# A change to a kernel

A Trainium2 kernel in Tile. Each change is traced through the code before it is run; then its result is given, and at the end why.

## The inputs

From the reference program:

~~~python
D_MODEL = 1024
BATCH = 1
SEQ = 512
DEPTH = 2
CTX_LEN = 256
GRID_W = 64
EPS = 1e-6
ROPE_BASE = 10000.0
Q_BLOCK = 128
f32 = jnp.float32
H_A = 4
DH_A = 64
DV_A = 2 * DH_A
A_W = H_A * DV_A
H_B = 4
DH_B = 128
B_W = H_B * DH_B
GDN_CHUNK = 64
CONV_K = 5
H_C = 8
DH_C = 128
WIN_R = 8
WIN_C = 16
MIX_ODD = H_C * DH_C
MIX_EVEN = A_W + B_W
EVEN_IN = 3 * A_W + 4 * B_W + 4 * H_B
EVEN_CUTS = [A_W, 2 * A_W, 3 * A_W, 3 * A_W + 3 * B_W, 3 * A_W + 4 * B_W]
FF_HIDDEN = ((8 * D_MODEL // 3 + 255) // 256) * 256
N_EVEN = (DEPTH + 1) // 2
N_ODD = DEPTH // 2
N_META = 16
MIX_WIDTH = D_MODEL
FOX_WIDTH = MIX_WIDTH // 2
RET_WIDTH = MIX_WIDTH - FOX_WIDTH
FOX_HEAD_DIM = 64
FOX_HEADS = FOX_WIDTH // FOX_HEAD_DIM
RET_HEADS = 4
RET_HEAD_DIM = RET_WIDTH // RET_HEADS
D_FF = -(-8 * D_MODEL // (3 * 256)) * 256
BLOCK_Q = 128
RET_CHUNK = 128
FGATE_BIAS_MEAN = 3.0
RET_LOG_GAMMA = tuple(math.log(1.0 - 2.0 ** (-5 - h)) for h in range(RET_HEADS))
IN_COLS = sum(IN_SIZES)
def setup_inputs(seed=0):
    out = dict(first_inputs(seed))
    for name, value in second_inputs(seed + 1).items():
        if name != "x":
            out[name + "_2"] = value
    return out
def setup_inputs(seed=0):
    import zlib
    import numpy as np
    out = dict(_drawn_inputs(seed))
    spreads = {}
    factors = {'norm_mix': 6.694,
     'norm_ffn': 4.158,
     'diff_qk_gain': 8.0,
     'diff_lambda': 8.0,
     'diff_subln': 37.632,
     'gdn_norm': 8.0,
     'na_qk_gain': 8.0,
     'na_rpb': 64.0,
     'ret_gn_2': 39.976,
     'ffn_norm_2': 8.61,
     'attn_norm_2': 4.536,
     'b_fgate_2': 60.696,
     'final_norm_2': 2.67}
    for name, (base, spread) in spreads.items():
        noise = np.random.default_rng([zlib.crc32(name.encode()), seed]).standard_normal(out[name].shape)
        drawn = base * np.exp(spread * noise) if base else spread * noise
        out[name] = __import__('jax').numpy.asarray(drawn.astype(out[name].dtype))
    for name, factor in factors.items():
        out[name] = (out[name] * factor).astype(out[name].dtype)
    return out
~~~

## The kernel

This version passes the check below. Parts that the changes do not touch are left out, as marked.

~~~python
import math
from contextlib import contextmanager
import numpy as np
import concourse.bacc as bacc
import concourse.bass as bass
import concourse.tile as tile
from concourse import mybir
from concourse.bass_utils import run_bass_kernel_spmd
F32 = mybir.dt.float32
F32R = mybir.dt.float32r
BF16 = mybir.dt.bfloat16
I32 = mybir.dt.int32
AF = mybir.ActivationFunctionType
ALU = mybir.AluOpType
AX = mybir.AxisListType
PSUM = bass.MemoryType.PSUM
P = 128
D = 1024
KT = D // P
T = 512
CTX = 256
TA = T + CTX
META = 16
TB = T + META
EPS = 1e-6
FF = 2816
NFF = FF // P
SLOT = 784
ZONE = 1584
NZONE = 25
LEAD = 3
LATE = 2
UNIT = 8
GRID_W = 64
NEG = -1.0e30
H_A = 4
H_B = 4
H_C = 8
FOX_H = 8
RET_H = 4
RET_LOG_GAMMA = tuple(math.log(1.0 - 2.0 ** (-5 - h)) for h in range(RET_H))
def _fm(w):
    k, n = w.shape
    return np.ascontiguousarray(
        w.reshape(k // P, P, n // P, P).transpose(2, 1, 0, 3)).reshape(n // P, P, k)
def _tm(w):
    k, n = w.shape
    return np.ascontiguousarray(
        w.reshape(2, 4, P, n // 256, 256).transpose(3, 0, 2, 1, 4)).reshape(n // 256, 2, P, 1024)
def _col(v):
    v = np.asarray(v)
    return np.ascontiguousarray(v.reshape(-1, P).T)
def _rows(v):
    v = np.asarray(v).reshape(1, -1)
    return np.ascontiguousarray(np.broadcast_to(v, (P, v.shape[1])))
def _down(w, groups):
    out = []
    for g0, g in groups:
        blk = w[g0 * P:(g0 + g) * P].reshape(g, P, KT, P).transpose(2, 1, 0, 3)
        out.append(np.ascontiguousarray(blk).reshape(-1))
    return np.concatenate(out)
FF_GROUPS = [(0, 8), (8, 7), (15, 7)]
def _headperm(n_heads, dh):
    idx = np.concatenate([np.arange(0, dh, 2), np.arange(1, dh, 2)])
    return np.concatenate([h * dh + idx for h in range(n_heads)])
def _na_tokens():
    tok = np.zeros(T, np.int64)
    for c in range(GRID_W):
        for r in range(T // GRID_W):
            tok[((c + 8) % GRID_W) * 8 + r] = r * GRID_W + c
    return tok
# ... lines 72 to 122 left out
def layout(i):
    g = {k: np.asarray(v) for k, v in i.items()}
    o = dict(_const_tables())
    x = np.concatenate([g["x"][0], g["ctx"][0]], 0)
    o["xin"] = np.ascontiguousarray(x.T.reshape(KT, P, TA).transpose(1, 0, 2))
# ... lines 128 to 181 left out
class K:
    def __init__(self, tc, a, out, ctx):
        self.tc, self.nc, self.a, self.out = tc, tc.nc, a, out
        self.cp = ctx.enter_context(tc.tile_pool(name="const", bufs=1))
# ... lines 186 to 188 left out
        self.zp = ctx.enter_context(tc.tile_pool(name="zones", bufs=1, reuse_waits="tile"))
        self.weights = {kind: [self.keep([P, 1024], kind, dt) for _ in range(n)]
                        for kind, dt, n in (("wraw", F32, 4), ("whi", F32R, 3), ("wlo", F32R, 3))}
        self.wnext = dict(wraw=0, whi=0, wlo=0)
        self.zones = [None] * NZONE
        self.zdt = [None] * NZONE
# ... lines 195 to 204 left out
    def nm(self, s):
        self.uid += 1
        return f"{self.ph}.{s}_{self.uid}"
    def take(self, n, dtype=F32, top=False, low=False, ring=False, pack=None):
# ... lines 209 to 237 left out
        if new:
            self.zones[z] = self.zp.tile([P, ZONE], dtype, tag=f"zone{z}", name=self.nm("zone"))
# ... lines 240 to 243 left out
    def give(self, z, i, u):
        self.clock += 1
        self.used[z, i:i + u] = self.clock
    def view(self, place, n, shape=None):
        z, i, _ = place
        t = self.zones[z][:, i * UNIT:i * UNIT + n]
        if shape is not None:
            t = t[:, :int(np.prod(shape[1:]))]
            if len(shape) == 3:
                t = t.rearrange("p (a b) -> p a b", a=shape[1])
        return t
    def slot(self, name="s", shape=None, dtype=F32, n=None, low=False, top=False, pack=False):
        n = n or self.width
        place = self.take(n, dtype, top, low, pack=name if pack else None)
        t = self.view(place, n, shape)
        self.owner[id(t)] = (place, t, name)
        return t
    def rslot(self, name="r", n=None, pack=False):
        return self.slot(name, dtype=F32R, n=n, pack=pack)
    def free(self, *ts):
        for t in ts:
            if isinstance(t, (list, tuple)):
                self.free(*t)
            else:
                self.give(*self.owner.pop(id(t))[0])
    def ringset(self, spec, fit=True):
        spec = dict(sorted(spec.items(), key=lambda s: -s[1][0]))
        for tag in [t for t in self.rings if fit == "fit" or self.rings[t][0] != spec.get(t)]:
            for place in self.rings.pop(tag)[1]:
                self.give(*place)
        for tag, (cols, n) in spec.items():
            if tag not in self.rings:
                self.rings[tag] = r = [(cols, n), [], 0]
                for _ in range(n):
                    r[1].append(self.take(cols, ring=fit))
    def ring(self, tag, shape=None, dtype=F32):
        r = self.rings[tag]
        place = r[1][r[2] % len(r[1])]
        r[2] += 1
        t = self.view(place, r[0][0], shape)
        return t if dtype == F32 else t.bitcast(dtype)
    def weight(self, kind):
        w = self.weights[kind]
        self.wnext[kind] += 1
        return w[self.wnext[kind] % len(w)]
    def phase(self, sbuf, psum):
        self.close()
        self.ringset(sbuf, "fit" if any(sbuf is s[0] for s in (self.LIN, self.LINA, self.MIX2)) else True)
        self.guard = self.tc.tile_pool(name=self.nm("psum"), bufs=1, space=PSUM, reuse_waits="tile")
        self.pp = self.guard.__enter__()
        self.ptags = psum
    def close(self):
        if self.guard is not None:
            self.guard.__exit__(None, None, None)
        self.guard = None
    def stream(self, st, ph=None):
        self.st = st
        if ph:
            self.ph = ph
    def staged(self, gen):
        self.flush()
        next(gen)
        self.defer = [gen, 0]
    def tick(self):
        if self.defer:
            self.defer[1] += 1
            if self.defer[1] == 2:
                self.flush(1)
            elif self.defer[1] >= 3:
                self.flush(2)
    def flush(self, steps=100):
        if self.defer:
            st, ph = self.st, self.ph
            gen = self.defer[0]
            for _ in range(steps):
                if next(gen, self) is self:
                    self.defer = None
                    break
            self.stream(st, ph)
    @contextmanager
    def later(self, n):
        p = self.tc.cur_priority
        self.tc.cur_priority = p + n
        yield
        self.tc.cur_priority = self.tc.cur_priority - n
    def spill(self, t):
        d = self.tc.dram_tile([P, TA], F32, name=self.nm("spill"))
        d3 = d if len(t.shape) == 2 else d.rearrange("p (t c) -> p t c", t=t.shape[1])
        self.nc.sync.dma_start(d3, t if len(t.shape) == 3 else t[:, :TA])
        self.free(t)
        return d
    def unspill(self, d, shape=None, top=False):
        t = self.slot("back", shape, top=top)
        self.nc.sync.dma_start(t if shape else t[:, :TA], d.rearrange("p (t c) -> p t c", t=6) if shape else d)
        return t
    def tmp(self, name="t", shape=None, dtype=F32):
        return self.ring("t" + self.st, shape, dtype)
    def ps(self, tag=None):
        tag = tag or self.st
        cols, bufs = self.ptags[tag]
        return self.pp.tile([P, cols], F32, tag=tag, name=self.nm(tag), bufs=bufs)
    def tiny(self, n, dtype=F32):
        return self.ring("s" + self.st, None, dtype)[:, :n]
    def keep(self, shape, name, dtype=F32):
        return self.cp.tile(shape, dtype, name=self.nm(name))
    def const(self, key):
        t = self.keep(list(self.a[key].shape), key)
        self.nc.scalar.dma_start(t, self.a[key])
        return t
# ... lines 353 to 387 left out
    def rsqrt_pool(self, x, n, scale, eps):
        nc = self.nc
        h, o = self.tiny(n), self.tiny(n)
        nc.gpsimd.tensor_scalar(h, x, scale, eps, ALU.mult, ALU.add)
        nc.gpsimd.tensor_tensor(o, h, self.mhalf[:, :n], ALU.pow)
        return o
# ... lines 394 to 406 left out
    def summed(self, xs, evict):
        def both(n, i, ps, c0):
            evict(n, i, ps, c0)
            self.stream("L", "norm")
            self.square_sum(i, n, xs[n][:, c0:c0 + ps.shape[1]])
        return both
    def rstd_rows(self, xs, c0, c1, part=None):
        if part is None:
            part = -1
            for k in range(KT):
                self.square_sum(part, k, xs[k][:, c0:c1])
        yield from self.rstd(self.sums[part], c1 - c0)
# ... lines 419 to 433 left out
        psb = self.ps("L")
# ... lines 435 to 440 left out
    def split_shift(self, hi, lo, tm, sh):
        nc = self.nc
        if sh is None:
            nc.scalar.copy(hi, tm)
            nc.vector.tensor_sub(lo, tm, hi.bitcast(F32))
        else:
            nc.scalar.activation(hi, tm, AF.Identity, bias=sh)
            nc.vector.scalar_tensor_tensor(lo, tm, sh, hi.bitcast(F32), ALU.add, ALU.subtract)
    def hn_slots(self, n):
        return tuple([self.rslot("hn", n, True) for _ in range(KT)] for _ in range(2))
    def norm_part(self, xs, c0, c1, hn, g, sh=None, d=0, part=None):
        nc = self.nc
        self.stream("L", "norm")
        yield from self.rstd_rows(xs, c0, c1, part)
        psb = self.psb
        for k in range(KT):
            tm = self.tmp("ntm")[:, :c1 - c0]
            nc.vector.scalar_tensor_tensor(tm, xs[k][:, c0:c1], g[:, k:k + 1], psb, ALU.mult, ALU.mult)
            self.split_shift(hn[0][k][:, c0 - d:c1 - d], hn[1][k][:, c0 - d:c1 - d], tm,
                             None if sh is None else sh[:, k:k + 1])
            yield
            self.stream("L", "norm")
    def fm_group(self, srcs, hi, lo, ks, splits, evicts, ws=None, late=0):
        nc = self.nc
        self.held = []
        ws = ws or [self.piece(src, len(srcs) > 3) for src in srcs]
        nk = len(ks)
        def products(ps, parts, j0, j1, c0, n):
            for j in range(j0, j1):
                wh, wl = parts[j // 4 if len(parts) > 1 else 0]
                c = (j % 4 if len(parts) > 1 else j) * P
                wc = slice(c, c + P)
                for w, x, a, b in ((wh, hi, j == 0, False), (wh, lo, False, False), (wl, hi, False, j == nk - 1)):
                    nc.tensor.matmul(ps[:, :n], w[:, wc], x[ks[j]][:, c0:c0 + n], start=a, stop=b)
# ... lines 475 to 480 left out
                    early.append(self.ps("L"))
                    products(early[-1], parts, 0, nk - late, c0, n)
            for t, (parts, evict) in enumerate(zip(ws, evicts)):
                ps = early[t] if late else self.ps("L")
# ... lines 485 to 488 left out
    def fm_parts(self, srcs, hi, lo, ks, parts, evict, after, keep, late=0):
        st, ph = self.st, self.ph
        held, mine = [], []
# ... lines 492 to 512 left out
    def fm_tile(self, src, hi, lo, ks, splits, evict):
        self.fm_group([src], hi, lo, ks, splits, [evict])
    def tm_chunk(self, src, hi, lo, tiles, evict, cols=None, kfirst=0, w=None):
# ... lines 516 to 518 left out
            def cols(x, k, t):
                return x[k][:, t * P:(t + 1) * P]
        pst = {}
        def step(t, k):
            if k == 0:
                if t == 4:
                    self.flush()
                pst[t] = self.ps("L")
            wh, wl = w[k // 4]
            wc = slice((k % 4) * 256, (k % 4 + 1) * 256)
            for x, ww, a, b in ((hi, wh, k == 0, False), (hi, wl, False, False), (lo, wh, False, k == KT - 1)):
                nc.tensor.matmul(pst[t][:, :256], cols(x, k, t), ww[:, wc], start=a, stop=b)
            if k == KT - 1:
                evict(t, pst[t][:, :256])
                self.tick()
# ... lines 534 to 539 left out
    def split_psum(self, ps, hi, lo, scale=None):
        nc = self.nc
        if scale is None:
            nc.scalar.copy(hi, ps)
            nc.vector.tensor_sub(lo, ps, hi.bitcast(F32))
        else:
            nc.scalar.activation(hi, ps, AF.Copy, scale=scale)
            nc.vector.scalar_tensor_tensor(lo, ps, scale, hi.bitcast(F32), ALU.mult, ALU.subtract)
# ... lines 548 to 561 left out
    def transposes(self, dst, srcs):
        for i, s in enumerate(srcs):
            m = s.shape[0]
            self.nc.tensor.transpose(dst[:, i * P:i * P + m], s, self.ident[:m, :m])
    def ffn(self, layer, hn, splits, halves, evict, after, extra=(), fast=False, rings=None, apart=True, mid=None, last_evict=None):
# ... lines 567 to 573 left out
            def gate(i, ps, c0):
                sils[i] = self.ring("sil")
                nc.scalar.activation(sils[i][:, :ps.shape[1]], ps, AF.Silu)
            def mul(i, ps, c0):
                if i == 0:
                    hid.extend((self.rslot("hh"), self.rslot("hl")))
                    hh.append(hid[0])
                    hl.append(hid[1])
                h, l = hid
                n = ps.shape[1]
                st = sils[i][:, :n]
                nc.vector.tensor_mul(st, ps, st)
                nc.scalar.copy(h[:, c0:c0 + n], st)
                nc.vector.tensor_sub(l[:, c0:c0 + n], st, h[:, c0:c0 + n].bitcast(F32))
# ... lines 588 to 650 left out
    def make_quads(self, hi, lo, h):
        nc = self.nc
        n = 2 * h
        held, first = [], []
        T = {i: ([], []) for i in range(1, 5)}
# ... lines 656 to 688 left out
    def end_quads(self, hi, lo):
        nc = self.nc
        T, h, _, first = self.quads
        for k, t in enumerate(first):
            dh, dl = (x[k][:, h:2 * h] for x in (hi, lo))
            nc.scalar.copy(dh, t[:, :h])
            nc.vector.tensor_sub(dl, t[:, :h], dh.bitcast(F32))
            T[1][0].append(dh)
            T[1][1].append(dl)
        self.free(first)
    def seven(self, ra, rb, hi, lo, quads, h, put):
        nc = self.nc
        T = quads[0]
# ... lines 702 to 706 left out
        def split(src):
            m = src.shape[-1]
            wh, wl = self.weight("whi"), self.weight("wlo")
            nc.scalar.copy(wh[:, :m], src)
            nc.vector.tensor_sub(wl[:, :m], src, wh[:, :m].bitcast(F32))
            return wh, wl
        def product(w, o, x):
            ps = self.ps("L")[:, :h]
            for k in range(4):
                wc = slice(o + k * P, o + (k + 1) * P)
                for ww, xx, st, sp in ((w[0], x[0], k == 0, False), (w[0], x[1], False, False),
                                       (w[1], x[0], False, k == 3)):
                    nc.tensor.matmul(ps, ww[:, wc], xx[k], start=st, stop=sp)
            return ps
        def part(k0, c0):
            return [[x[k][:, c0:c0 + h] for k in range(k0, k0 + 4)] for x in (hi, lo)]
# ... lines 723 to 751 left out
        def put(tile, half, ps, more):
            c = slice(half * h, half * h + h)
            dst = (su if tile else sg)[:, c]
            nc.vector.tensor_add(dst, ps, more)
            if not tile:
                nc.scalar.activation(dst, dst, AF.Silu)
# ... lines 758 to 766 left out
        def enter():
            self.stream("L", "ada")
# ... lines 769 to 814 left out
    def gain_cols(self, l, v, s, norm):
        g = self.keep([P, KT], "gcol")
        self.nc.vector.scalar_tensor_tensor(g, self.mod[l][:, v, s * 8:(s + 1) * 8], 1.0, norm,
                                            ALU.add, ALU.mult)
        return g
# ... lines 820 to 972 left out
    def gdn_gates(self, hi, lo):
# ... lines 974 to 976 left out
        def evict(i, ps, c0):
            nc.vector.tensor_copy(raw[:64, c0:c0 + ps.shape[1]], ps[:64])
# ... lines 979 to 987 left out
        def v(i):
            return c[:, i, :].rearrange("p (t e) -> p t e", e=8)
        B, LA, EG, EGL, GL = v(0), v(1), v(2), v(3), v(4)
# ... lines 991 to 1021 left out
        nc.vector.tensor_mul(v(11), B, EG)
        self.g = dict(B=B, LA=LA, EG=EG, EGL=EGL, GL=GL, BEG=v(11))
    def log1p_exp(self, x, o, e, u, w):
        nc = self.nc
        nc.vector.tensor_scalar(e, x, -1.0, None, ALU.mult)
        nc.vector.tensor_tensor(e, e, x, ALU.min)
        nc.scalar.activation(e, e, AF.Exp)
        nc.vector.tensor_scalar(u, e, 1.0, None, ALU.add)
        nc.scalar.activation(o, u, AF.Ln)
        nc.vector.tensor_scalar(w, u, -1.0, None, ALU.add)
        nc.vector.tensor_sub(e, e, w)
        nc.vector.reciprocal(w, u)
        nc.vector.tensor_mul(e, e, w)
        nc.vector.tensor_add(o, o, e)
# ... lines 1036 to 1043 left out
            def evict(i, ps, c0):
                nc.scalar.copy(raw[:, 2:514] if i == 0 else raw[:, 518:774], ps)
# ... lines 1046 to 1059 left out
        def evict(i, ps, c0):
            nc.scalar.activation(gt[:, c0:c0 + ps.shape[1]], ps, AF.Silu)
        self.fm_tile(self.a["w_gdn"][13 + h], hi, lo, range(KT), self.S0, evict)
        return res, gt
    def six(self, mm, evict):
        for i in range(2):
            ps = self.ps()
            for t in range(3 * i, 3 * i + 3):
                mm(ps[:, (t - 3 * i) * P:(t - 3 * i + 1) * P], t)
            evict(ps[:, :384], 3 * i)
    def sixT(self, src, evict):
        self.six(lambda o, t: self.nc.tensor.transpose(o, src(t), self.ident), evict)
    def into(self, dst):
        return lambda ps, t: self.nc.scalar.copy(dst[:, t:t + 3, :].rearrange("p t c -> p (t c)"), ps)
    def gdn_prep(self, h, qkv):
# ... lines 1075 to 1103 left out
        for d in range(2):
            e = 4 * d + h
            def bc(key):
                return self.g[key][:, :, e:e + 1].to_broadcast(C6)
            rh = self.tmp("grh", C6)
            nc.gpsimd.tensor_mul(rh, self.tri[:, 1 + 2 * d].unsqueeze(1).to_broadcast(C6), bc("LA"))
            E = self.tmp("gE", C6)
# ... lines 1111 to 1116 left out
            L = self.slot("gL", C6)
            nc.vector.tensor_mul(L, E, kk)
            nc.gpsimd.tensor_mul(L, L, bc("B"))
# ... lines 1120 to 1122 left out
            if d:
# ... lines 1124 to 1126 left out
                L = L2
            st.append(dict(L=L, aq=aq, qT=qT, k=k, v=v, e=e, d=d, h=h))
        self.free(kk, qk)
        qd = self.spill(qT)
# ... lines 1131 to 1136 left out
    def gdn_base(self, sts):
# ... lines 1138 to 1158 left out
        for j, s in enumerate(sts):
            X = self.slot("gX", [P, 6, P])
# ... lines 1161 to 1165 left out
    def gdn_solve(self, s, kv):
# ... lines 1167 to 1169 left out
        X, L, d = s["X"], s["L"], s["d"]
        def flat(t, i):
            return t[:, i:i + 3, :].rearrange("p t c -> p (t c)")
        Y = self.slot("gY", C6)
# ... lines 1174 to 1178 left out
        def sub(dst, src):
            return lambda ps, i: nc.vector.tensor_sub(flat(dst, i), flat(src, i), ps)
# ... lines 1181 to 1183 left out
        X = X1
# ... lines 1185 to 1203 left out
        def bc(key):
            return self.g[key][:, :, e:e + 1].to_broadcast(C6)
        bv, kb = self.tmp("gbv", C6), self.tmp("gkb", C6)
        nc.gpsimd.tensor_mul(bv, v, bc("B"))
# ... lines 1208 to 1214 left out
    def gdn_scan(self, sts, gates):
# ... lines 1216 to 1227 left out
        S = {}
# ... lines 1229 to 1286 left out
            def evict(ps, t):
                c = slice(t * P, (t + 3) * P)
                nc.vector.scalar_tensor_tensor(g[:, c], ps, self.gdnn, g[:, c], ALU.mult, ALU.mult)
# ... lines 1290 to 1300 left out
            def evict(t, ps):
                o = ro[t // 3][:, t % 3, :]
                nc.scalar.copy(o, ps)
                sq = self.tmp("nsq")
                nc.gpsimd.tensor_mul(sq[:, :256], o, o)
                nc.vector.tensor_reduce(out=ss[:, 2 * t:2 * t + 2],
                                        in_=sq[:, :256].rearrange("p (m d) -> p m d", d=P),
                                        op=ALU.add, axis=AX.X)
# ... lines 1309 to 1333 left out
    def na_attend(self, c, fms, vv):
# ... lines 1335 to 1337 left out
        for hh in range(2):
# ... lines 1339 to 1341 left out
            nc.scalar.dma_start(bias[:, :768], self.a["nab"][h])
            po = self.ps("Ao")
            for j in range(4):
                kts = [j, (j + 1) % 4, 4, 5]
# ... lines 1346 to 1379 left out
    HS = [(0, 272), (272, 256)]
    def copier(self, s):
        return lambda i, ps, c0: self.nc.scalar.copy(s[:, c0:c0 + ps.shape[1]], ps)
    def hy_tile(self, l, j, hi, lo, evict):
        self.fm_tile(self.a["w_hy"][l, j], hi, lo, range(KT), self.HS, evict)
# ... lines 1385 to 1389 left out
                def evict(i, ps, c0):
                    nc.scalar.activation(o[:, c0:c0 + ps.shape[1]], ps, act)
# ... lines 1392 to 1397 left out
        def put(tile, half, ps, more):
            dst = outs[tile][:, half * h:half * h + h]
            nc.vector.tensor_add(dst, ps, more)
            if acts[tile] != AF.Copy:
                nc.scalar.activation(dst, dst, acts[tile])
# ... lines 1403 to 1437 left out
        nc.tensor.matmul(ps[:META, 32:40], self.tri[:META, 0, :META], y[:META, 32:40], start=True, stop=True)
        nc.tensor.matmul(ps[:, 64:96], self.ones, y[:, 0:32], start=True, stop=True)
        c = self.tiny(40)
        run = self.tiny(8)
        nc.vector.tensor_copy(c[:, 0:8], ps[:, 0:8])
        nc.vector.tensor_copy(run, ps[:, 64:72])
        for t in range(1, 5):
            r = slice(0, P if t < 4 else META)
            nc.vector.tensor_add(c[r, 8 * t:8 * t + 8], run[r], ps[r, 8 * t:8 * t + 8])
            if t < 4:
                nc.vector.tensor_add(run, run, ps[:, 64 + 8 * t:72 + 8 * t])
        pr = self.ps()
        for t in range(4):
            nc.tensor.transpose(pr[:8, t * P:(t + 1) * P], c[:, 8 * t:8 * t + 8], self.ident)
        pq = self.ps()
        nc.tensor.transpose(pq[:8, 0:META], c[:META, 32:40], self.ident[:META, :META])
        rh, rl = self.rslot("hn", pack=True), self.rslot("hn", pack=True)
        for p, a, n in ((pr, 0, T), (pq, T, META)):
            nc.scalar.activation(rh[:8, a:a + n], p[:8, :n], AF.Copy, scale=-8.0)
            nc.vector.scalar_tensor_tensor(rl[:8, a:a + n], p[:8, :n], -8.0, rh[:8, a:a + n].bitcast(F32),
                                           ALU.mult, ALU.subtract)
        return rh, rl
    def fox_tail(self, lhs, fk, vs, rows, mix):
        nc = self.nc
        self.stream("A", "foxt")
        e = self.tmp("fte")
        m = self.tiny(8)
        parts = []
        for i, (c0, n) in enumerate(self.HS):
            ps = self.ps()
            for p in range(4):
                nc.tensor.matmul(ps[32 * p:32 * p + 32, :n], lhs[:, 32 * p:32 * p + 32], fk[p][:, c0:c0 + n],
                                 start=True, stop=True, tile_position=(0, 32 * p))
            pb = self.ps()
            for j, r in enumerate(rows):
                nc.tensor.matmul(pb[:, :n], self.hsel[:8, :], r[:8, c0:c0 + n], start=j == 0, stop=j == 1)
            nc.scalar.copy(e[:, c0:c0 + n], pb[:, :n])
            if i:
                nc.vector.tensor_add(e[:, T:TB], e[:, T:TB], self.tmask)
            nc.vector.tensor_tensor_reduce(out=e[:, c0:c0 + n], in0=ps[:, :n], in1=e[:, c0:c0 + n], scale=0.125,
                                           scalar=-3.0e38 if i == 0 else m[:, 0:1], op0=ALU.add, op1=ALU.max,
                                           accum_out=m[:, i:i + 1])
        nc.vector.tensor_scalar(m[:, 2:3], m[:, 1:2], -1.0, None, ALU.mult)
        nc.scalar.activation(e[:, :TB], e[:, :TB], AF.Exp, bias=m[:, 2:3], accum_out=m[:, 3:4])
        nc.vector.reciprocal(m[:, 4:5], m[:, 3:4])
        nc.vector.tensor_scalar(e[:, :TB], e[:, :TB], m[:, 4:5], None, ALU.mult)
        pt, pz = self.tmp("fpt"), self.ring("tail")
        ps = self.ps()
        self.transposes(ps, [e[:, t * P:(t + 1) * P] for t in range(4)])
        nc.scalar.copy(pt[:, :T], ps)
        ps = self.ps()
        nc.tensor.transpose(ps[:META, :P], e[:, T:TB], self.ident)
        nc.scalar.copy(pz[:META], ps[:META, :P])
        pe = self.ps("Ao")
        for p, (v, vt) in enumerate(vs):
            o = pe[:, p * P:(p + 1) * P]
            for t in range(4):
                nc.tensor.matmul(o, v[:, t * P:(t + 1) * P], pt[:, t * P:(t + 1) * P], start=t == 0, stop=False)
            nc.tensor.matmul(o, vt[:META], pz[:META], start=False, stop=True)
        for h in range(8):
            fs = slice(64 * (h % 2), 64 * (h % 2) + 64)
            c = (h // 2) * P + h * META
            nc.scalar.copy(mix[h // 2][fs, T:TB], pe[fs, c:c + META])
        self.free(fk, [v for v, _ in vs])
    def fox_pair(self, p, fq, fk, v, rows, lhs, f):
        nc = self.nc
        self.stream("A", "fox")
        for r in range(2):
            fs = slice(64 * r, 64 * r + 64)
            nc.gpsimd.tensor_copy(lhs[fs, 32 * p + 16 * r:32 * p + 16 * r + 16], fq[fs, T:TB])
        po = self.ps("Ao")
        cbs = []
        for r in range(2):
            cb = self.ring("cb")
            pb = self.ps()
            sel = self.identr[:8, 2 * p + r:2 * p + r + 1].to_broadcast([8, P])
            for j, rw in enumerate(rows):
                nc.tensor.matmul(pb, sel, rw[:8, 0:T], start=j == 0, stop=j == 1)
            nc.scalar.copy(cb, pb)
            cbs.append(cb)
        for tiles in ((0, 1), (2,), (3,)):
            wide = P * sum(i + 1 for i in tiles)
            off = {i: P if tiles == (0, 1) and i else 0 for i in tiles}
            ss = [self.ps() for _ in range(2)]
            for i in tiles:
                n = (i + 1) * P
                for a, b in ((0, n - P), (n - P, n)):
                    for r in range(2 if b > a else 0):
                        fs = slice(64 * r, 64 * r + 64)
                        nc.tensor.matmul(ss[r][:, off[i] + a:off[i] + b], fq[fs, i * P:n], fk[fs, a:b],
                                         start=True, stop=b < n)
                for r in range(2):
                    nc.tensor.matmul(ss[r][:, off[i] + n - P:off[i] + n], self.identb, self.negm[:, 0],
                                     start=False, stop=True)
            dts = []
            for r in range(2):
                e, m = self.tmp("fe"), self.tiny(10)
                for i in tiles:
                    n = (i + 1) * P
                    o = off[i]
                    si, ei, mi = ss[r][:, o:o + n], e[:, o:o + n], m[:, 5 * (i % 2):5 * (i % 2) + 5]
                    nc.vector.tensor_tensor_reduce(out=ei, in0=si, in1=cbs[r][:, :n], scale=0.125, scalar=-3.0e38,
                                                   op0=ALU.add, op1=ALU.max, accum_out=mi[:, 0:1])
                    nc.vector.tensor_scalar(mi[:, 1:2], mi[:, 0:1], -1.0, None, ALU.mult)
                    nc.scalar.activation(ei, ei, AF.Exp, bias=mi[:, 1:2], accum_out=mi[:, 2:3])
                    nc.vector.reciprocal(mi[:, 3:4], mi[:, 2:3])
                    nc.vector.tensor_scalar(ei, ei, mi[:, 3:4], None, ALU.mult)
                pt, dt = self.ps(), self.tmp("fdt")
                self.transposes(pt, [e[:, c:c + P] for c in range(0, wide, P)])
                nc.scalar.copy(dt[:, :wide], pt[:, :wide])
                dts.append(dt)
            for i in tiles:
                o = off[i]
                for t in range(i + 1):
                    for r in range(2):
                        nc.tensor.matmul(po[64 * r:64 * r + 64, i * P:(i + 1) * P],
                                         v[:, t * P + 64 * r:t * P + 64 * r + 64],
                                         dts[r][:, o + t * P:o + (t + 1) * P], start=t == 0, stop=t == i,
                                         tile_position=(0, 64 * r))
        nc.scalar.copy(f[:, 0:T], po)
    def ret_rotate(self, o):
        nc = self.nc
        n = TB // 2
        for c in (slice(0, n), slice(n, TB)):
            tm = self.tmp("rtm")[:, :n]
            nc.vector.tensor_mul(tm[0:64], o[64:128, c], self.rots[64:128, c])
            nc.vector.tensor_mul(tm[64:128], o[0:64, c], self.rots[0:64, c])
            nc.vector.tensor_mul(o[:, c], o[:, c], self.rotc[:, c])
            nc.gpsimd.tensor_add(o[:, c], o[:, c], tm)
    def ret_head(self, l, h, q, k, v, gate):
        nc = self.nc
        self.stream("B", "ret")
        v, vt = v
        dec = self.ring("dec")
        nc.sync.dma_start(dec, self.a["dec"][:, h * TB:(h + 1) * TB])
        p0, p1, p4 = self.slot("rp"), self.slot("rp"), self.tiny(META)
        pts = []
        for j in range(5):
            w = P if j < 4 else META
            n = TB - j * P
            dst = (p0, p1[:, 0:400], self.slot("rp") if j == 2 else None, None, p4)[j]
            if j == 2:
                p2 = dst
            if j == 3:
                dst = p2[:, 272:416]
            cuts = [(0, 264), (264, 528)] if j == 0 else [(0, n)]
            for a, b in cuts:
                ps = self.ps()
                nc.tensor.matmul(ps[:w, :b - a], k[:, j * P:j * P + w], q[:, j * P + a:j * P + b],
                                 start=True, stop=True)
                nc.vector.tensor_mul(dst[:w, a:b], ps[:w, :b - a], dec[:w, a:b])
            pts.append(dst)
        po = self.ps()
        pz = self.ps()
        def out(i):
            return po[:, i * P:(i + 1) * P] if i < 4 else pz[:META, 0:P]
        for i in range(5):
            m = P if i < 4 else META
            for j in range(i + 1):
                w = P if j < 4 else META
                nc.tensor.matmul(out(i), pts[j][:w, (i - j) * P:(i - j) * P + m], v[:, j * P:(j + 1) * P] if j < 4 else vt[:META],
                                 start=j == 0, stop=j == i)
        self.free(p0, p1, p2)
        st = self.tiny(30).rearrange("p (t c) -> p t c", c=6)
        mv = self.tiny(10).rearrange("p (t c) -> p t c", c=2)
        nc.gpsimd.memset(mv, 0.0)
        for i in range(5):
            r = slice(0, P if i < 4 else META)
            nc.vector.bn_stats(out=st[r, i, :], in_=out(i))
            nc.vector.bn_aggr(out=mv[r, i, :], in_=st[r, i, :])
        r = self.rsqrt(mv[:, :, 1], 5, 1.0, EPS)
        on, oz = self.slot("ron"), self.ring("tail")
        for i in range(5):
            w = P if i < 4 else META
            nc.vector.tensor_scalar(on[:, i * P:(i + 1) * P] if i < 4 else oz[:META], out(i), mv[:w, i, 0:1], r[:w, i:i + 1],
                                    ALU.subtract, ALU.mult)
        gn = self.retgn[:, 4 * l + h:4 * l + h + 1]
        pt = self.ps()
        self.transposes(pt, [on[:, i * P:(i + 1) * P] for i in range(4)])
        nc.vector.scalar_tensor_tensor(gate[:, :T], pt, gn, gate[:, :T], ALU.mult, ALU.mult)
        pt = self.ps()
        nc.tensor.transpose(pt[:, :META], oz[:META], self.ident[:META, :META])
        nc.vector.scalar_tensor_tensor(gate[:, T:TB], pt[:, :META], gn, gate[:, T:TB], ALU.mult, ALU.mult)
        self.free(on)
        return gate
    LIN0 = (dict(ada=(1024, 3), row=(256, 1), acc=(512, 2), sil=(256, 4), tL=(512, 3), sL=(8, 10)), dict(L=(512, 7), E=(512, 1)))
    LIN = (dict(acc=(384, 2), sil=(272, 8), tL=(272, 4), sL=(8, 10)), dict(L=(512, 8)))
    LINA = (dict(LIN[0], row=(256, 1)), LIN0[1])
    FAST = (dict(sL=(8, 10), sg=(TB, 2), su=(TB, 2), sp=(TB, 2), ws=(1024, 2),
                 w4=(512, 2)), LIN[1])
    FASTA = dict(FAST[0], row=(256, 1))
    MIX0A = (dict(tL=(512, 2), tD=(SLOT, 5), cy=(SLOT, 1), sL=(8, 10), sD=(24, 12), sG=(16, 10)),
             dict(L=(512, 2), D=(1024, 2), T=(512, 2)))
    MIX0B = (dict(row=(256, 1), cy=(SLOT, 1), tG=(SLOT, 4), tB=(256, 2), tS=(SLOT, 4), gbase=(1024, 1),
                  gkg=(P, 6), gst0=(P, 2), gst1=(P, 2), sL=(8, 10), sG=(16, 10), sS=(16, 10), sC=(8, 10)),
             dict(L=(512, 2), G=(512, 2), S=(512, 2), C=(512, 2)))
    MIX0C = (dict(MIX0B[0], gst2=(P, 2), gst3=(P, 2)), dict(L=(512, 2), G=(512, 2), S=(512, 2), C=(512, 2)))
    MIX1 = (dict(row=(256, 1), acc=(512, 1), tL=(256, 3), tA=(512, 4), bias=(768, 2), sL=(8, 10), sA=(16, 10)),
            dict(L=(512, 3), A=(512, 3), Ao=(512, 2)))
    MIX2 = (dict(sp=(TB, 1), ws=(1024, 1), w4=(512, 1), acc=(512, 1), tL=(272, 3), tA=(TB, 6), cb=(T, 2), dec=(TB, 1), vtail=(P, 8), tail=(P, 2), ftl=(P, 1), sL=(8, 10), sA=(48, 12), sB=(32, 10)),
            dict(L=(512, 2), A=(512, 3), Ao=(512, 1), B=(512, 2)))
    def setup(self):
        nc, a = self.nc, self.a
        cv = self.const("cvec")
        self.sil = cv
        nc.scalar.activation(cv, cv, AF.Silu)
        self.ident = self.const("ident")
        self.identb = self.keep([P, P], "identb", BF16)
        nc.vector.tensor_copy(self.identb, self.ident)
        self.eps = self.keep([P, 1], "eps")
        nc.vector.memset(self.eps, EPS)
        self.mhalf = self.keep([P, 12], "mhalf")
        nc.vector.memset(self.mhalf, -0.5)
        self.ones = self.keep([P, P], "ones")
        nc.vector.memset(self.ones, 1.0)
        self.adab = self.const("ada_b")
        self.norms = self.const("norms")
        self.tri = self.const("tri").rearrange("p (s c) -> p s c", s=4)
        nm = self.slot("negm", n=256)
        nc.scalar.dma_start(nm, a["negm"])
        self.negm = self.keep([P, 2, P], "negmb", BF16)
        nc.vector.tensor_copy(self.negm.rearrange("p a b -> p (a b)"), nm)
        self.free(nm)
    def setup2(self):
        nc = self.nc
        self.identr = self.keep([8, 8], "identr", F32R)
        nc.vector.tensor_copy(self.identr, self.ident[:8, :8])
        hs = self.const("hsel")
        self.hsel = self.keep([P, P], "hselr", F32R)
        nc.vector.tensor_copy(self.hsel, hs)
        self.tmask = self.const("tmask")
        self.bfg = self.const("bfg")
        self.retgn = self.const("retgn")
    def norm_cols(self, kind, l):
        i = {"mix": 0, "ffn": 2, "attn2": 4, "ffn2": 6, "final": 8}[kind] + l
        return self.norms[:, i * 8:(i + 1) * 8]
    def load_x(self, k0=0, k1=KT, eng=None):
        if k0 == 0:
            self.xt = []
        for k in range(k0, k1):
            self.xt.append(self.slot("x", n=SLOT, pack=True))
            (eng or self.nc.scalar).dma_start(self.xt[k][:, META:META + TA], self.a["xin"][:, k, :])
        return [t[:, META:META + TA] for t in self.xt]
    def layer0(self):
        nc, a = self.nc, self.a
        mod = self.mod[0]
        self.phase(dict(self.LIN0[0], ada=(1024, 8), acc=(TA, 1), sq=(TA, 3), arow=(512, 1)), self.LIN0[1])
        self.stream("L", "start")
        xs = self.load_x(eng=nc.sync)
        self.setup()
        nt = TA // P
        acc = self.ring("acc")
        for k in range(KT):
            sq = self.ring("sq") if k else acc
            nc.scalar.activation(sq, xs[k], AF.Square)
            if k:
                nc.vector.tensor_add(acc, acc, sq)
        ps = self.ps("L")
        for t in range(nt):
            nc.tensor.matmul(ps[:, t * 64:(t + 1) * 64], acc[:, t * P:(t + 1) * P], self.ones[:, :64],
                             start=True, stop=True)
        rs = self.rsqrt(ps[:, :nt * 64].rearrange("p (t c) -> p t c", c=64)[:, :, 0], nt, 1.0 / D, EPS)
        rb = self.ring("acc")
        for c0, c1 in ((0, T), (T, TA)):
            psb = self.ps("L")
            for t in range(c0 // P, c1 // P):
                nc.tensor.matmul(psb[:, t * P - c0:(t + 1) * P - c0], rs[:, t:t + 1].to_broadcast([P, P]),
                                 self.ident, start=True, stop=True)
            nc.scalar.copy(rb[:, c0:c1], psb[:, :c1 - c0])
        self.stream("L", "dproj")
        w = [self.piece(a["w_dk"][0][h])[0] for h in range(2)]
        hi, lo = self.hn_slots(SLOT)
        g = self.keep([P, 2, KT], "gcol")
        for q in range(4):
            self.ada_quarter(q)
            self.stream("L", "norm")
            ks = slice(2 * q, 2 * q + 2)
            for v in range(2):
                nc.vector.scalar_tensor_tensor(g[:, v, ks], mod[:, v, 8 + 2 * q:10 + 2 * q], 1.0,
                                               self.norm_cols("mix", 0)[:, ks], ALU.add, ALU.mult)
            for k in range(KT)[ks]:
                tm = self.ring("sq")
                for v, c0, c1 in ((0, 0, T), (1, T, TA)):
                    nc.vector.scalar_tensor_tensor(tm[:, c0:c1], xs[k][:, c0:c1], g[:, v, k:k + 1], rb[:, c0:c1],
                                                   ALU.mult, ALU.mult)
                    self.split_shift(hi[k][:, c0:c1], lo[k][:, c0:c1], tm[:, c0:c1], mod[:, v, k:k + 1])
        self.free(self.xt)
        with self.later(300):
            self.diff_setup()
        self.convw, self.gdnn, self.mask1 = self.const("conv"), self.const("gd_n"), self.const("mask1")
        gates, mixd, mixg, qkv = {}, [], [], {}
        def head(h):
            mixd.append(self.spill(self.diff_head(h)))
        def project(h):
            qkv[h], g = self.gdn_project(h, hi, lo)
            gates[h] = self.spill(g)
        self.diff_project(0, hi, lo, lambda: self.phase(*self.MIX0A), w)
        head(0)
        self.diff_project(1, hi, lo)
        self.free([r[2] for r in self.rope])
        head(1)
        self.gdn_gates(hi, lo)
        head(2)
        head(3)
        project(0)
        project(1)
        self.phase(*self.MIX0B)
        sts = {}
        def ada(*secs):
            with self.later(400):
                for s in secs:
                    for _ in self.ada_section(0, s):
                        pass
        def prep(h):
            sts[h] = self.gdn_prep(h, qkv[h])
        def solve(h):
            kv = [self.unspill(sts[h][0][key], [P, 6, P]) for key in "kv"]
            for s in sts[h]:
                self.gdn_solve(s, kv)
            self.free(kv)
        def scan(h, i):
            mixg.extend(self.gdn_scan(sts[h] + sts[i], gates))
        prep(0)
        prep(1)
        self.gdn_base(sts[0] + sts[1])
        project(2)
        project(3)
        self.free(hi, lo)
        prep(2)
        prep(3)
        ada(2)
        self.gdn_base(sts[2] + sts[3])
        solve(0)
        solve(1)
        self.phase(*self.MIX0C)
        ada(3)
        scan(0, 1)
        solve(2)
        ada(4, 5)
        solve(3)
        halves = [(self.rslot("mh"), self.rslot("ml")) for _ in mixd]
        mixd = self.split_f32([self.unspill(d) for d in mixd], TA, None, halves)
        self.load_x(0, 5)
        scan(2, 3)
        self.stream("L", "outp")
        xs = self.load_x(5)
        def add(s):
            def evict(n, i, ps, c0):
                x = xs[n][:, c0:c0 + ps.shape[1]]
                v = int(c0 >= T)
                nc.vector.scalar_tensor_tensor(x, ps, mod[:, v, s * 8 + n:s * 8 + n + 1], x, ALU.mult, ALU.add)
            return evict
        self.outp(a["w_eo"], mixd, 0, 4, self.S0, add(2), TA)
        self.phase(*self.LINA)
        self.width = TB
        g = [self.gain_cols(0, v, 4, self.norm_cols("ffn", 0)) for v in range(2)]
        hn = self.hn_slots(TB)
        S3 = [(0, 256), (256, 256), (T, CTX)]
        def after(i):
            if i < 2:
                c0, n = S3[i]
                self.staged(self.norm_part(xs, c0, c0 + n, hn, g[0], mod[:, 0, 24:32], 0, i))
        plain, summed = add(2), self.summed(xs, add(2))
        self.outp(a["w_eo"], mixg, 4, 4, S3, lambda n, i, ps, c0: (summed if i < 2 else plain)(n, i, ps, c0), TA, after)
        def extra():
            for s in (1, 0, 2, 4, 3, 5):
                yield from self.ada_section(1, s, "ada", "E")
        hc, nx = [], []
        def after(i):
            if i == 0:
                hc.extend([self.rslot("hc", CTX) for _ in range(KT)] for _ in range(2))
                self.staged(self.norm_part(xs, T, TA, hc, g[1], mod[:, 1, 24:32], T))
            else:
                self.flush()
        def mid():
            nx.extend(self.hn_slots(SLOT))
            return self.norm1(xs, 0, nx)
        self.ffn(0, hn, S3[:2], S3[:2], add(5), after, (), True, self.LIN0[0], False)
        self.width = CTX
        self.ffn(0, hc, [(0, CTX)], [(0, CTX)], lambda n, i, ps, c0: add(5)(n, 1, ps, T),
                 lambda i: self.staged(self.norm1(xs, 1, nx, 1)), extra(), mid=mid,
                 last_evict=lambda n, i, ps, c0: self.summed(xs, add(5))(n, 1, ps, T))
        self.width = SLOT
        return xs, nx
    def outp(self, w, mix, k0, nk, splits, evict, n, after=None, order=None):
        self.stream("L", "outp")
        mh, ml = mix if isinstance(mix, tuple) else self.split_f32(mix, n, order)
        srcs = [w[i, :, k0 * P:(k0 + nk) * P] for i in range(KT)]
        if after:
            self.fm_parts(srcs, mh, ml, range(nk), splits, evict, after, 6 if n == TA else 8)
        else:
            for n, src in enumerate(srcs):
                self.fm_tile(src, mh, ml, range(nk), splits, lambda i, ps, c0: evict(n, i, ps, c0))
        self.free(mh, ml)
    def norm1(self, xs, i, hn, part=None):
        nc, mod = self.nc, self.mod[1]
        self.stream("L", "norm")
        g = self.gain_cols(1, i, 1, self.norm_cols("mix", 1))
        if i:
            yield from self.norm_part(xs, T, TA, hn, g, mod[:, 1, 0:8], 0, part)
            return
        def put(t, c0, c1):
            return t[:, 8 * c0:8 * c1].rearrange("p (c r) -> p c r", r=8)
        def cols(t):
            return t.rearrange("p (r c) -> p c r", c=GRID_W)
# ... lines 1843 to 1866 left out
        def queries(x, k, t):
            if t == 3:
                return self.wrap[0 if x is hn[0] else 1][k]
            return x[k][:, 64 + t * P:64 + (t + 1) * P]
        def keys(x, k, t):
            return x[k][:, t * P:(t + 1) * P]
# ... lines 1873 to 1882 left out
        def evict(s):
            def add(n, i, ps, c0):
                x = xs[n][:, c0:c0 + ps.shape[1]]
                nc.vector.scalar_tensor_tensor(x, ps, mod[:, 0, 8 * s + n:8 * s + n + 1], x, ALU.mult, ALU.add)
            return add
        def order(t):
            return t[:, :T].rearrange("p (c r) -> p r c", r=8)
# ... lines 1890 to 1895 left out
        def after(i):
            self.staged(self.norm_part(xs, 256 * i, 256 * i + 256, h2, g, mod[:, 0, 24:32], 0, i))
# ... lines 1898 to 1900 left out
        nx, after = self.norm2(xh, "attn2", 0, self.HS)
        def last(n, i, ps, c0):
            evict(5)(n, i, ps, c0)
            c0, w = self.HS[i]
            self.stream("L", "norm")
            self.square_sum(i, n, xh[n][:, c0:c0 + w])
        self.ffn(1, h2, halves, halves, evict(5), after, fast=True, last_evict=last)
        return xh, nx
    def norm2(self, xs, kind, l, parts, sums=True):
        nx = []
        def after(i):
            if i == 0:
                nx.extend(self.hn_slots(TB))
            c0, n = parts[i]
            self.staged(self.norm_part(xs, c0, c0 + n, nx, self.norm_cols(kind, l), part=i if sums else None))
        return nx, after
# ... lines 1917 to 1993 left out
            def order(t):
                return t[:, META:]
        def add(n, i, ps, c0):
            x = xs[n][:, c0:c0 + ps.shape[1]]
            nc.vector.tensor_add(x, x, ps)
# ... lines 1999 to 2001 left out
        nx, after = self.norm2(xs, "ffn2", l, parts)
# ... lines 2003 to 2006 left out
            def after(i):
                self.staged(self.final(xs, *parts[i], i))
        summed = self.summed(xs, add)
        def last(n, i, ps, c0):
            summed(n, i, ps, c0)
            if l:
                x = xs[n][:, c0:c0 + ps.shape[1]]
                nc.scalar.activation(x, x, AF.Copy, scale=self.norm_cols("final", 0)[:, n:n + 1])
# ... lines 2015 to 2029 left out
    def run(self):
        xs, hn = self.layer0()
        xs, hn = self.layer1(xs, hn)
        self.setup2()
        for l in range(2):
            hn = self.hybrid(l, hn)
        self.flush()
        self.close()
def build(nc, arrays, program=None):
    from contextlib import ExitStack
    aps = {n: nc.dram_tensor(f"in_{n}_dram", a.shape, mybir.dt.from_np(a.dtype), kind="ExternalInput").ap()
           for n, a in arrays.items()}
    out = nc.dram_tensor("out_0_dram", (D, T), F32, kind="ExternalOutput").ap()
    with tile.TileContext(nc) as tc, ExitStack() as ctx:
        k = K(tc, aps, out, ctx)
        (program or K.run)(k)
    return k
def kernel(**inputs):
    arrays = layout(inputs)
    nc = bacc.Bacc("TRN2", target_bir_lowering=False, num_devices=1)
    build(nc, arrays)
    r = run_bass_kernel_spmd(nc, [{f"in_{n}_dram": a for n, a in arrays.items()}], core_ids=[0])
    got = np.asarray(r.results[0]["out_0_dram"])
    return np.ascontiguousarray(got.T)[None]
~~~

## The check

Each version is built for the chip and then run in the instruction-level simulator with its race detector on. The run must end, and the outputs must be finite and agree with the reference within bounds. A version can fail by a data race, a semaphore race, a deadlock, NaN or inf, wrong values, a read of memory that it has not written, or a refusal by the build. The simulator fills memory that was never written with NaN and refuses most reads of bytes that still belong to an earlier tile. Tile gives a tile its slot at its first write; tiles of one tag take their slots in the order in which the code first writes them, while other ready work may be reordered; a deadlock over slots is found when the kernel is built.

## Change 1, to the kernel above

~~~diff
--- before.py
+++ after.py
@@ -1635,7 +1635,7 @@
     MIX1 = (dict(row=(256, 1), acc=(512, 1), tL=(256, 3), tA=(512, 4), bias=(768, 2), sL=(8, 10), sA=(16, 10)),
             dict(L=(512, 3), A=(512, 3), Ao=(512, 2)))
     MIX2 = (dict(sp=(TB, 1), ws=(1024, 1), w4=(512, 1), acc=(512, 1), tL=(272, 3), tA=(TB, 6), cb=(T, 2), dec=(TB, 1), vtail=(P, 8), tail=(P, 2), ftl=(P, 1), sL=(8, 10), sA=(48, 12), sB=(32, 10)),
-            dict(L=(512, 2), A=(512, 3), Ao=(512, 1), B=(512, 2)))
+            dict(L=(512, 3), A=(512, 3), Ao=(512, 1), B=(512, 1)))
     def setup(self):
         nc, a = self.nc, self.a
         cv = self.const("cvec")
~~~

### Trace

1. The diff has one hunk, in the PSUM half of `MIX2`.
 - `L=(512, 2)` becomes `L=(512, 3)`: one more slot for tag `L`.
 - `B=(512, 2)` becomes `B=(512, 1)`: tag `B` falls to a single slot.
 - `A=(512, 3)` and `Ao=(512, 1)` stay. No SBUF ring, shape, index or explicit semaphore changes.

2. Does PSUM space still fit? A tile `[P, 512]` in F32 takes 512 × 4 = 2048 bytes per partition, one bank. Before: 2 + 3 + 1 + 2 = 8 banks. After: 3 + 3 + 1 + 1 = 8 banks. The Trainium skill's PSUM page gives 8 banks of 2 KiB per partition, so the pool fills PSUM exactly. `phase` calls `self.close()` before opening the next pool, so the previous phase's banks are given back first. Space closes.

3. Tag `L`, now with 3 slots. `ps` returns `self.pp.tile([P, cols], F32, tag=tag, name=..., bufs=bufs)`, with bufs = 3. `fm_group` takes `self.ps("L")` for each product and `seven` takes `self.ps("L")[:, :h]`. One more slot only loosens the waits. Each tile keeps its own bank and each group still begins with `start=True`, so written-bits of one group are not cleared by another. Closed by the separate bank per tile.

4. Who uses tag `B` under `MIX2`? `self.stream("B", "ret")` in `ret_head` makes `self.ps()` resolve to tag `B`. `dec=(TB, 1)`, `tail` and `sB` occur in `MIX2`, and `ret_head` asks for `self.ring("dec")` and `self.ring("tail")`; only `MIX2` among the printed phases has them. So `ret_head` runs in this phase with one `B` slot. The bodies of `ret` and `hybrid` are left out; the ring names tie the phase anyway.

5. The score loop of `ret_head`. j = 0: w = 128, cuts (0, 264) and (264, 528). The first `ps` is written by a matmul and read by `nc.vector.tensor_mul(dst[:w, a:b], ps[:w, :b - a], dec[:w, a:b])`, after which it has no accessor. The second `ps` then takes the slot. j = 1: n = 400, one tile. j = 4: w = 16, n = 16, one tile. Each tile's last reader needs only that tile, `dec` and a destination. Does one slot suffice for these six tiles? Yes, they are serialized without a cycle, closed by the `tensor_mul` being the sole reader.

6. The output tiles. `po = self.ps()` and `pz = self.ps()` are created together, and slots are assigned at first write.
 - i = 0: `out(0)` is `po[:, 0:128]`; one matmul with j = 0. This first write gives `po` the only `B` slot.
 - i = 2: `out(2)` is `po[:, 256:384]`, three matmuls, j = 0, 1, 2.
 - i = 3: `out(3)` is `po[:, 384:512]`, four matmuls.
 - i = 4: `out(4)` is `pz[:META, 0:P]`; its j = 0 matmul is the first write of `pz` and needs a `B` slot.
 `pz` can therefore start only after `po` is released, which depends on every accessor of `po`.

7. Can `po` be released before `pz` is written? Its readers are:
 - `nc.vector.bn_stats(out=st[r, i, :], in_=out(i))` for i = 0..3. These need only `po`.
 - `nc.vector.tensor_scalar(on[:, i * P:(i + 1) * P] if i < 4 else oz[:META], out(i), mv[:w, i, 0:1], r[:w, i:i + 1], ...)` for i = 0..3. These need `r`.
 `r = self.rsqrt(mv[:, :, 1], 5, 1.0, EPS)` takes all five statistics columns. Column 4 on partitions 0..15 is written by `bn_aggr(out=mv[r, 4, :], in_=st[r, 4, :])`, whose input comes from `bn_stats` on `out(4)`, that is `pz`. The body of `rsqrt` is left out, but its argument names column 4 and n = 5, and `r[:w, 4:5]` is consumed.

8. The chain closes: the `pz` matmul waits for the release of `po`; that release waits for `tensor_scalar` on `out(0)`..`out(3)`; those wait for `r`; `r` waits for `mv[:, 4, 1]`; that waits for `bn_stats` on `pz`, which waits for the `pz` matmul. Might reordering break it? Every link is a data or slot dependency, so no priority choice removes one. Could `pz` go before `po`? Tiles of one tag are first written in code order, and even swapped, `pz` is read by `tensor_scalar` at i = 4, which needs `r` and hence `po`. Two `B` banks broke this cycle; one cannot.

9. Later `B` tiles, `pt` twice, are each written by transposes and read by one `scalar_tensor_tensor`, so they add no second cycle. `fox_tail` holds `ps` and `pb` at once, and `fox_pair` holds two `ss` plus `pt`, in tag `A` with 3 unchanged slots, and `po`/`pe` sit in `Ao`.

10. Weighing: space and tag `L` are sound. The circular wait between `po` and `pz` in the first `ret_head` is certain on every schedule, and it is met when slots are allotted during the build, before any value is simulated. The forecast is a deadlock over the single `B` slot.

Verdict before the run: it deadlocks (chance of passing: 2 in 100).

### Result

The version deadlocked.

~~~text
DeadlockException: Deadlock detected!
Tile norm.zone_1900_27379 (needed by I-28494, InstMemset from kernel.py::1603) is waiting for a slot of tag 'zone11' of pool 'zones' (bufs=1); all of that tag's slots are held by gsolve.zone_565_5360.
Tile norm.zone_1899_27378 (needed by I-27384, InstMemset from kernel.py::1925) is waiting for a slot of tag 'zone14' of pool 'zones' (bufs=1); all of that tag's slots are held by gsolve.zone_563_5358.
Tile norm.zone_1897_27376 (needed by I-27709, InstMemset from kernel.py::1427) is waiting for a slot of tag 'zone18' of pool 'zones' (bufs=1); all of that tag's slots are held by outp.zone_666_6044.
Tile ret.B_1501_21066 (needed by I-21077, InstMatmult from kernel.py::1598) is waiting for a slot of tag 'B' of pool 'norm.psum_1412' (bufs=1); all of that tag's slots are held by ret.B_1500_21065.
Tile retproj.L_1549_21709 (needed by I-21710, InstMatmult from kernel.py::719) is waiting for a slot of tag 'L' of pool 'norm.psum_1412' (bufs=3); all of that tag's slots are held by retproj.L_1540_21548, retproj.L_1547_21677, retproj.L_1548_21692.
If the tiles on a line above must be live at the same time, raise bufs= for their tag or give some of them another tag.
  line 2050, in kernel: build(nc, arrays)
  line 2043, in build: with tile.TileContext(nc) as tc, ExitStack() as ctx:
~~~

## Trying a fix

Steps 6 to 8 found it: `ret.B_1501_21066`, needed by matmul I-21077, is `pz`, and `ret.B_1500_21065` is `po`, holding the only `B` slot. A repair must end every read of one tile before the other is first written, still with one bank.

~~~diff
--- before.py
+++ after.py
@@ -1588,14 +1588,16 @@
                 nc.vector.tensor_mul(dst[:w, a:b], ps[:w, :b - a], dec[:w, a:b])
             pts.append(dst)
-        po = self.ps()
-        pz = self.ps()
+        pz, po = self.ps(), self.ps()
+        oz = self.ring("tail")
         def out(i):
-            return po[:, i * P:(i + 1) * P] if i < 4 else pz[:META, 0:P]
-        for i in range(5):
+            return po[:, i * P:(i + 1) * P] if i < 4 else oz[:META]
+        for i in (4, 0, 1, 2, 3):
             m = P if i < 4 else META
             for j in range(i + 1):
                 w = P if j < 4 else META
-                nc.tensor.matmul(out(i), pts[j][:w, (i - j) * P:(i - j) * P + m], v[:, j * P:(j + 1) * P] if j < 4 else vt[:META],
-                                 start=j == 0, stop=j == i)
+                nc.tensor.matmul(out(i) if i < 4 else pz[:META, 0:P], pts[j][:w, (i - j) * P:(i - j) * P + m],
+                                 v[:, j * P:(j + 1) * P] if j < 4 else vt[:META], start=j == 0, stop=j == i)
+            if i == 4:
+                nc.scalar.copy(oz[:META], pz[:META, 0:P])
         self.free(p0, p1, p2)
         st = self.tiny(30).rearrange("p (t c) -> p t c", c=6)
@@ -1607,5 +1609,5 @@
             nc.vector.bn_aggr(out=mv[r, i, :], in_=st[r, i, :])
         r = self.rsqrt(mv[:, :, 1], 5, 1.0, EPS)
-        on, oz = self.slot("ron"), self.ring("tail")
+        on = self.slot("ron")
         for i in range(5):
             w = P if i < 4 else META
~~~

`pz` is now written first and its only reader is the copy to `oz`, so it is released before `po` starts. Statistics and normalisation of the last 16 rows then use SBUF, in place, with unchanged values. The `tail` ring still advances once per head, and PSUM stays at 8 banks. The waits on zones and tag `L` are likely consequences of the stalled head; a second holder of `B` in left-out lines is the remaining risk. Chance of passing: 88 in 100.

The patched version passed the check.

The run confirms that `ret_head` builds and agrees with the reference with one `B` bank; the patched version was not run on a chip. The waits on zones and tag `L` are gone too, which fits the reading of them as consequences, and no second holder of `B` in left-out lines stopped the build. The sentence above that begins "A repair must" is too strict: the message also offers another tag for one of the tiles, a way that was not tried here. The patch cures the fault and keeps the change whole. It gives up having both output tiles open at once: `po` now waits for the copy out of `pz`, an added instruction.

## Why change 1 failed

The deciding rule, from the stated check and the message: PSUM tiles of one tag that must be live together need a slot each, or the build finds a deadlock. A tile is live until its last access, and here that access of the first tile, a read, needed a value computed from the second. `B=(512, 2)` protected the same `ret_head` lines before the change.

On a chip. The build stops while the instructions are being ordered, so no program exists and nothing reaches a chip.

The trace in hindsight. The forecast was right, and steps 6 to 8 decided it; they hold. Step 9 overcounts tag `A` in `fox_pair`: the last read of `ss[0]` comes before the first `pt` is written, so two `ss` and `pt` need not be live together. Recounted: 3 + 3 + 1 + 1 = 8 banks, six score tiles (two for j = 0, four for j = 1 to 4), n = 400 at j = 1. The result settles the doubt in step 4 about the left-out `ret` and `hybrid`, since pool `norm.psum_1412` holds `B` with bufs=1 and `L` with bufs=3. The message does not name `rsqrt`, but a `po` that is never released agrees with step 7's reading of that left-out body. Step 10's "first `ret_head`" is likely, as the message names no head. The patched version shows that one `B` bank suffices once `pz` is emptied before `po` is written, so step 8's "one cannot" is true of the instructions as traced and not of the bank count alone.

To carry over. When a change lowers the `bufs` of a PSUM tag, list the tiles of that tag that are live together, and check whether any late reader of the first needs a value computed from the second, as `r` does between `po` and `pz`.
